# A change to a kernel

A Trainium2 kernel in Tile for eight cores. Each change is traced through the code before it is run; then its result is given, and at the end why.

## The reference

~~~python
import math
import jax, jax.numpy as jnp
from jax import lax
import numpy as np
D_MODEL = 2048
BATCH = 1
SEQ = 256
DEPTH = 2
N_HEADS = 8
N_KV_HEADS = 2
HEAD_DIM = 128
GQA_GROUP = N_HEADS // N_KV_HEADS
ATTN_WIDTH = N_HEADS * HEAD_DIM
KV_WIDTH = N_KV_HEADS * HEAD_DIM
Q_BLOCK = 128
ROPE_THETA = 10000.0
ROPE_PAIRS = HEAD_DIM // 4
N_FOURIER_GROUPS = 8
FOURIER_GROUP_CH = 128
FOURIER_WIDTH = N_FOURIER_GROUPS * FOURIER_GROUP_CH
OFF_Q = 0
OFF_K = OFF_Q + ATTN_WIDTH
OFF_V = OFF_K + KV_WIDTH
OFF_F = OFF_V + KV_WIDTH
OFF_GA = OFF_F + FOURIER_WIDTH
OFF_GF = OFF_GA + D_MODEL
IN_WIDTH = OFF_GF + D_MODEL
D_FF = 5632
CONV_W = 3
N_META = 16
GRID_W = 64
NORM_EPS = 1e-6
kernel_name = "hybrid_gqa_fourier_convffn_encoder"
def _rmsnorm(x, g):
    xf = x.astype(jnp.float32)
    y = xf * lax.rsqrt(jnp.mean(xf * xf, axis=-1, keepdims=True) + NORM_EPS)
    return (y * g.astype(jnp.float32)).astype(x.dtype)
def _rope_half(x, cos, sin):
    x1, x2 = jnp.split(x, 2, axis=-1)
    c = cos[:, None, :]
    s = sin[:, None, :]
    return jnp.concatenate([x1 * c - x2 * s, x1 * s + x2 * c], axis=-1)
def _rope_2d(x, cos_r, sin_r, cos_c, sin_c):
    half = HEAD_DIM // 2
    return jnp.concatenate([_rope_half(x[..., :half], cos_r, sin_r),
                            _rope_half(x[..., half:], cos_c, sin_c)], axis=-1)
def _attend_block(qb, k, v):
    scale = 1.0 / math.sqrt(HEAD_DIM)
    s = jnp.einsum('bqkgd,bskd->bkgqs', qb, k, preferred_element_type=jnp.float32) * scale
    p = jax.nn.softmax(s, axis=-1).astype(v.dtype)
    return jnp.einsum('bkgqs,bskd->bqkgd', p, v)
def _dwconv3_centred(u, w, b):
    up = jnp.pad(u, ((0, 0), (1, 1), (0, 0)))
    return up[:, :-2] * w[0] + up[:, 1:-1] * w[1] + up[:, 2:] * w[2] + b
def setup_float32(seed: int = 0) -> dict:
    key = jax.random.key(0)
    ks = jax.random.split(key, 16)
    f32 = jnp.float32
    n = lambda k, shape, fan_in: jax.random.normal(k, shape, f32) * (fan_in ** -0.5)
    return {
        "x": jax.random.normal(ks[0], (BATCH, SEQ, D_MODEL), f32),
        "meta_tokens": jax.random.normal(ks[1], (N_META, D_MODEL), f32),
        "norm_mix": 1.0 + 0.05 * jax.random.normal(ks[2], (DEPTH, D_MODEL), f32),
        "norm_ffn": 1.0 + 0.05 * jax.random.normal(ks[3], (DEPTH, D_MODEL), f32),
        "w_in": n(ks[4], (DEPTH, D_MODEL, IN_WIDTH), D_MODEL),
        "b_gate": 0.02 * jax.random.normal(ks[5], (DEPTH, 2 * D_MODEL), f32),
        "q_norm": 1.0 + 0.05 * jax.random.normal(ks[6], (DEPTH, HEAD_DIM), f32),
        "k_norm": 1.0 + 0.05 * jax.random.normal(ks[7], (DEPTH, HEAD_DIM), f32),
        "w_attn_br": n(ks[8], (DEPTH, ATTN_WIDTH, D_MODEL), ATTN_WIDTH),
        "w_four": n(ks[9], (DEPTH, FOURIER_WIDTH, D_MODEL), FOURIER_WIDTH),
        "w_out": n(ks[10], (DEPTH, D_MODEL, D_MODEL), D_MODEL),
        "w_up": n(ks[11], (DEPTH, D_MODEL, 2 * D_FF), D_MODEL),
        "w_conv": n(ks[12], (DEPTH, CONV_W, D_FF), CONV_W),
        "b_conv": 0.02 * jax.random.normal(ks[13], (DEPTH, D_FF), f32),
        "w_down": n(ks[14], (DEPTH, D_FF, D_MODEL), D_FF),
    }
def reference_float32(x, meta_tokens, norm_mix, norm_ffn, w_in, b_gate, q_norm, k_norm,
              w_attn_br, w_four, w_out, w_up, w_conv, b_conv, w_down):
    B, n_tok, D = x.shape
    ROWS = n_tok // GRID_W
    L = n_tok + N_META
    n_blocks = n_tok // Q_BLOCK
    f32 = jnp.float32
    rows = jnp.repeat(jnp.arange(ROWS, dtype=f32), GRID_W)
    cols = jnp.tile(jnp.arange(GRID_W, dtype=f32), ROWS)
    zeros_meta = jnp.zeros((N_META,), f32)
    pos_r = jnp.concatenate([zeros_meta, rows])
    pos_c = jnp.concatenate([zeros_meta, cols])
    inv_freq = 1.0 / (ROPE_THETA ** (jnp.arange(ROPE_PAIRS, dtype=f32) / ROPE_PAIRS))
    ang_r = pos_r[:, None] * inv_freq[None, :]
    ang_c = pos_c[:, None] * inv_freq[None, :]
    cos_r, sin_r = jnp.cos(ang_r).astype(x.dtype), jnp.sin(ang_r).astype(x.dtype)
    cos_c, sin_c = jnp.cos(ang_c).astype(x.dtype), jnp.sin(ang_c).astype(x.dtype)
    meta = jnp.broadcast_to(meta_tokens.astype(x.dtype)[None], (B, N_META, D))
    h_stream = jnp.concatenate([meta, x], axis=1)
    for i in range(DEPTH):
        h = _rmsnorm(h_stream, norm_mix[i])
        proj = h @ w_in[i]
        q = proj[..., OFF_Q:OFF_K].reshape(B, L, N_HEADS, HEAD_DIM)
        k = proj[..., OFF_K:OFF_V].reshape(B, L, N_KV_HEADS, HEAD_DIM)
        v = proj[..., OFF_V:OFF_F].reshape(B, L, N_KV_HEADS, HEAD_DIM)
        f = proj[..., OFF_F:OFF_GA]
        gates = proj[..., OFF_GA:] + b_gate[i]
        g_attn = jax.nn.sigmoid(gates[..., :D])
        g_four = jax.nn.sigmoid(gates[..., D:])
        q = _rope_2d(_rmsnorm(q, q_norm[i]), cos_r, sin_r, cos_c, sin_c)
        k = _rope_2d(_rmsnorm(k, k_norm[i]), cos_r, sin_r, cos_c, sin_c)
        q = q.reshape(B, L, N_KV_HEADS, GQA_GROUP, HEAD_DIM)
        o_meta = _attend_block(q[:, :N_META], k, v).reshape(B, N_META, ATTN_WIDTH)
        q_blocks = q[:, N_META:].reshape(B, n_blocks, Q_BLOCK, N_KV_HEADS, GQA_GROUP, HEAD_DIM)
        q_blocks = jnp.moveaxis(q_blocks, 1, 0)
        o_real = lax.map(lambda qb: _attend_block(qb, k, v), q_blocks)
        o_real = jnp.moveaxis(o_real, 0, 1).reshape(B, n_tok, ATTN_WIDTH)
        attn = jnp.concatenate([o_meta, o_real], axis=1)
        a_br = attn @ w_attn_br[i]
        fg = f.reshape(B, L, N_FOURIER_GROUPS, FOURIER_GROUP_CH).astype(jnp.float32)
        fr = jnp.fft.fft2(fg, axes=(1, 3), norm="ortho").real.astype(x.dtype)
        s_br = fr.reshape(B, L, FOURIER_WIDTH) @ w_four[i]
        merged = g_attn * a_br + g_four * s_br
        h_stream = h_stream + merged @ w_out[i]
        h2 = _rmsnorm(h_stream, norm_ffn[i])
        up = h2 @ w_up[i]
        u_gate = _dwconv3_centred(up[..., :D_FF], w_conv[i], b_conv[i])
        u_val = up[..., D_FF:]
        h_stream = h_stream + (jax.nn.silu(u_gate) * u_val) @ w_down[i]
    return h_stream[:, N_META:]
_drawn_inputs = setup_float32
def setup_float32(seed=0):
    import zlib
    import numpy as np
    out = dict(_drawn_inputs(seed))
    spreads = {}
    factors = {'b_gate': 8.0, 'q_norm': 8.0, 'k_norm': 8.0, 'b_conv': 4.121}
    for name, (base, spread) in spreads.items():
        noise = np.random.default_rng([zlib.crc32(name.encode()), seed]).standard_normal(out[name].shape)
        drawn = base * np.exp(spread * noise) if base else spread * noise
        out[name] = __import__('jax').numpy.asarray(drawn.astype(out[name].dtype))
    for name, factor in factors.items():
        out[name] = (out[name] * factor).astype(out[name].dtype)
    return out
def setup_inputs():
    return {k: jnp.asarray(v).astype(jnp.bfloat16) for k, v in setup_float32(0).items()}
def reference(**inputs):
    out = reference_float32(**{k: v.astype(jnp.float32) for k, v in inputs.items()})
    return jax.tree.map(lambda v: v.astype(jnp.bfloat16), out)
~~~

## The kernel

This version passes the check below. Parts that the changes do not touch are left out, as marked.

~~~python
from contextlib import ExitStack
import numpy as np
import concourse.bass as bass
from concourse import mybir
from concourse.masks import make_identity
BF = mybir.dt.bfloat16
FH = mybir.dt.float16
F32 = mybir.dt.float32
AF = mybir.ActivationFunctionType
OP = mybir.AluOpType
AX = mybir.AxisListType
E = mybir.EngineType
L = 272
D = 2048
EPS = 1e-6
ALL = ("core_a", "core_b", "hbm")
KT = [(0, 128), (128, 128), (256, 16)]
NMAX = 146
RNG = [
    dict(win=[(0, 146), (146, 272)], mid=[(0, 146), (146, 272)], out=[(0, 145), (145, 272)]),
    dict(win=[(0, 145), (145, 272)], mid=[(15, 145), (145, 272)], out=[(16, 144), (144, 272)]),
]
LOADS_IN_FLIGHT = 3
def input_shard_spec():
    return {
        "w_attn_br": (None, None, ALL),
        "w_four": (None, None, ALL),
        "w_out": (None, None, ALL),
        "w_down": (None, None, ALL),
        "norm_ffn": (None, ALL),
        "w_conv": (None, None, ALL),
        "b_conv": (None, ALL),
    }
def _constants():
    rows = np.concatenate([np.zeros(16), np.repeat(np.arange(4), 64)])
    cols = np.concatenate([np.zeros(16), np.tile(np.arange(64), 4)])
# ... lines 37 to 58 left out
def kernel(tc, ins, outs):
# ... lines 60 to 77 left out
    ):
# ... lines 79 to 81 left out
        def psum(name="b"):
            return pp.tile([128, 512], F32, name=name, tag="b")
        def grid(p, k, n):
            return p[:, 0:k * n].rearrange("p (k n) -> p k n", k=k)
        blank = cp.tile([128, 128], BF, name="blank")
        dve.memset(blank[:], 0.0)
        def warm(k):
            p = psum("warm")
            for _ in range(k):
                pe.matmul(p[:, 0:128], blank[:], blank[:], start=True, stop=True)
        warm(30)
        full = cp.tile([128, 144], F32, name="full")
        rot = cp.tile([128, 2 * L], FH, name="rot")
        dft = cp.tile([128, 256 + 4 * L], FH, name="dft")
        tail = cp.tile([128, 2 * L], FH, name="tail")
        xt = sta.tile([128, 2, D], BF, name="xt")
        xm = sta.tile([16, D], BF, name="xm")
        x, meta = ins["x"], ins["meta_tokens"]
        vr0 = cp.tile([16, 128], BF, name="vr0")
        xm2 = sta.tile([128, 256], BF, name="xm2")
# ... lines 102 to 108 left out
        idb = cp.tile([128, 128], BF, name="idb")
        make_identity(nc, idb[:])
        pool.memset(tail[:], 0.0)
        W = {n: wp.tile([128, k, c], BF, name=n) for n, k, c in (
# ... lines 113 to 116 left out
        def load(dst, src, flight=LOADS_IN_FLIGHT):
            i = sp.dma_start(out=dst, in_=src)
            for dep in ([loads[-flight]] if len(loads) >= flight else []) + [hold.pop() for _ in hold[:]]:
                tc.add_manual_dep(i.ins, dep.ins.name,
                                  mybir.DependencyInfo(mybir.DependencyClass.Sync, mybir.DependencyReason.DATA),
                                  reason="loads in flight")
            loads.append(i)
        def cols(l, name, src, off, n, base=0, flight=LOADS_IN_FLIGHT):
            t = W[name]
            kk = src.shape[1] // 128
            step = 8 if n < 200 else 4 if n < 300 else 2
            for k0 in range(0, kk, step):
                load(t[:, k0:k0 + step, base:base + n],
                     src[l, k0 * 128:(k0 + step) * 128, bass.ds(off, n)].rearrange("(k p) c -> p k c", p=128), flight)
        wi, wu, wd = ins["w_in"], ins["w_up"], ins["w_down"]
        vr1 = cp.tile([18, 128], BF, name="vr1")
        vr2 = cp.tile([88, 64], BF, name="vr2")
        AC = [ap.tile([128, 6 * NMAX], BF, name=f"ac{i}") for i in range(2)]
        xo = AC[0][:, 0:512].rearrange("p (t c) -> p t c", t=2)
        xmo = AC[1][0:16, 0:256]
        def load_kv(l):
            load(W["kv"][:], wi[l, bass.ds(pid * 256, 256), 1024:1536].rearrange("(k p) c -> p k c", p=128))
        def load_qf(l):
            cols(l, "q", wi, pid * 128, 128)
            cols(l, "f", wi, pid * 128 + 1536, 128)
        def load_branches(l):
            cols(l, "gf", wi, pid * 256 + 4608, 256)
            cols(l, "ga", wi, pid * 256 + 2560, 256)
            cols(l, "wf", ins["w_four"], 0, 256)
            cols(l, "wa", ins["w_attn_br"], 0, 256)
            cols(l, "wo", ins["w_out"], 0, 256)
        def load_up(l, part):
            if part == 0:
                cols(l, "G0", wu, pid * 704, 256)
            else:
                cols(l, "GV", wu, pid * 704 + 256, 448, flight=4)
                cols(l, "GV", wu, pid * 704 + 5632, 448, base=448, flight=4)
                cols(l, "V0", wu, pid * 704 + 448 + 5632, 256)
        def load_down(l):
            for r in range(8):
                load(W["d"][:, 5 * r:5 * r + 5], wd[l, r * 704:r * 704 + 640].rearrange("(k p) c -> p k c", p=128))
            for i in range(2):
                load(W["d"][64 * i:64 * i + 64, 40:44], wd[l].rearrange("(i t x) c -> t x i c", t=2, x=704)[i, 640:704])
# ... lines 160 to 163 left out
        idh = cp.tile([128, 128], FH, name="idh")
        oneb = cp.tile([128, 128], BF, name="oneb")
        ones128 = cp.tile([128, 128], BF, name="ones128")
        one8 = cp.tile([8, 128], F32, name="one8")
        one32 = cp.tile([128, 128], F32, name="one32")
        epsb = cp.tile([128, 1], F32, name="epsb")
        dummy = cp.tile([128, 1], F32, name="dummy")
        ss = ap.tile([128, 4], F32, name="ss")
# ... lines 172 to 176 left out
        def load_vectors():
            for l in range(2):
                for g in range(2):
                    r = 4 * l + 2 * g
                    pool.dma_start(out=vr1[r:r + 2, :],
                                 in_=ins["b_gate"][l, bass.ds(pidp * 256 + 2048 * g, 256)].rearrange("(k p) -> k p", p=128))
            pool.dma_start(out=vr1[8:10, :], in_=ins["q_norm"][:, :])
            pool.dma_start(out=vr1[10:12, :], in_=ins["k_norm"][:, :])
            pool.dma_start(out=vr1[12:16, :], in_=ins["norm_ffn"][:, :].rearrange("l (k p) -> (l k) p", p=128))
            pool.dma_start(out=vr1[16:18, :], in_=ins["norm_mix"][1, bass.ds(pidp * 256, 256)].rearrange("(k p) -> k p", p=128))
        def load_own():
            pool.dma_start(out=vr2[0:66, :], in_=ins["w_conv"][:, :, :].flatten().rearrange("(r c) -> r c", c=64))
            pool.dma_start(out=vr2[66:88, :], in_=ins["b_conv"][:, :].flatten().rearrange("(r c) -> r c", c=64))
            pool.dma_start(out=xo, in_=x[0, :, bass.ds(pidp * 256, 256)].rearrange("(t p) c -> p t c", p=128))
            pool.dma_start(out=xmo, in_=meta[:, bass.ds(pidp * 256, 256)])
# ... lines 192 to 195 left out
        cl = lambda i, s: cl2[:, i, s] if i < 2 else cl3[:, s]
        def preload(func):
            act.activation(out=dummy[:], in_=epsb[:], func=func)
        g0 = cp.tile([128, 16], F32, name="g0")
# ... lines 200 to 203 left out
        h0 = ap.tile([128, 16, L], FH, name="h0")
        junk = [sta.tile([128, D], BF, name=f"junk{i}") for i in range(2)]
# ... lines 206 to 231 left out
        XT = [(xt[:, 0], 128, 16, 0), (xt[:, 1], 128, 144, 1), (xm, 16, 0, 2)]
# ... lines 233 to 237 left out
        rp = ap.tile([128, L], F32, name="rp")
        rpi = ap.tile([128, L], F32, name="rpi")
        cc_ = ap.tile([128, L], F32, name="cc_")
        dgs = [cp.tile([128, 128], F32, name=f"dg32{i}") for i in range(3)]
        def scale_rows():
            dve.tensor_tensor(out=ss[:, 0:1], in0=ss[:, 0:1], in1=ss[:, 3:4], op=OP.add)
            for i in range(3):
                sel = id32 if i < 2 else full[:, 128:144]
                dve.tensor_scalar(out=dgs[i][:, 0:128 if i < 2 else 16], in0=sel, scalar1=ss[:, i:i + 1], scalar2=None,
                                  op0=OP.mult)
        def first_scale():
            p = psum("prp")
            for s, n, o, i in XT:
                pe.matmul(p[:, o:o + n], one32[:], dgs[i][:, 0:n], start=True, stop=True)
            act.activation(out=cc_[:], in_=p[:, 0:L], func=AF.Abs_reciprocal_sqrt, scale=1.0 / D, bias=epsb[:])
            dve.tensor_scalar(out=rpi[:], in0=p[:, 0:L], scalar1=1.0 / D, scalar2=EPS, op0=OP.mult, op1=OP.add)
            dve.tensor_tensor(out=rpi[:], in0=rpi[:], in1=cc_[:], op=OP.mult)
        def vectors():
            psv2 = psum("psv2")
            pe.matmul(psv2[:, 0:18], vr1[:], idb[0:18, 0:18], start=True, stop=True)
            dve.tensor_copy(out=vec[:], in_=psv2[:, 0:18])
            dve.tensor_scalar(out=vec[:, 0:8], in0=vec[:, 0:8], scalar1=0.5, scalar2=None, op0=OP.mult)
            dve.tensor_scalar(out=vec[:, 8:10], in0=vec[:, 8:10], scalar1=float(128 ** -0.5), scalar2=None, op0=OP.mult)
        vec = cp.tile([128, 18], F32, name="vec")
        cw = cp.tile([128, 8, 6], F32, name="cw")
        def small_late():
            psc = psum("psc")
            idg = idb[0:88, 0:88].rearrange("p (g b) -> p g b", b=11)
            pe.matmul(grid(psc, 8, 6)[0:64], vr2[:], idg[:, :, 0:11:2], start=True, stop=True)
            pe.matmul(grid(psc, 8, 6)[64:128, :, 0:5], vr2[:], idg[:, :, 1:11:2], start=True, stop=True)
            dve.tensor_copy(out=cw[0:64], in_=grid(psc, 8, 6)[0:64])
            dve.tensor_copy(out=cw[64:128, :, 0:5], in_=grid(psc, 8, 6)[64:128, :, 0:5])
            for j in range(2):
                p = psum("pr")
                for n, o, i in ((128, 16, 0), (128, 144, 1), (16, 0, 2)):
                    src_ = xmo[:, j * 128:(j + 1) * 128] if n == 16 else xo[:, i, j * 128:(j + 1) * 128]
                    pe.matmul(p[:, o:o + n], src_, idb[:n, :n], start=True, stop=True)
                act.copy(out=hs[:, j], in_=p[:, 0:L])
        hs = ap.tile([128, 2, L], F32, name="hs")
        gr = ap.tile([128, 2, L], F32, name="gr")
        st_pool.__exit__(None, None, None)
        lp = stack.enter_context(tc.sbuf_pool(name="late", bufs=1, reuse_waits="tile"))
        sets = [[ap.tile([128, 17 * 145 if (i, j) == (2, 0) else 16 * NMAX], BF, name=f"set{i}{j}") for j in range(2)]
                for i in range(3)]
        kvr = [ap.tile([128, 16 * NMAX], BF, name="kvr"), sets[2][0]]
        late = [ap.tile([128, 2048 + 128 * i], BF, name=f"late{i}") for i in range(2)]
        ssr = [ap.tile([8, NMAX], F32, name=f"ssr{i}") for i in range(6)]
        AG = "R p f -> S p R f"
        groups = [list(range(8))]
        def slots(t, n, dt=BF, base=0):
            v = t[:] if dt == BF else t[:].bitcast(dt)
            return v[:, base:base + 8 * n].rearrange("p (r f) -> p r f", r=8)
        def f32t(name):
            return lp.tile([128, 2 * NMAX], F32, name=name, tag="f", bufs=8)
        def b16t(name, dt=BF):
            return lp.tile([128, 2 * NMAX], dt, name=name, tag="h", bufs=5)
        def v2(t, n):
            return t[:, 0:2 * n].rearrange("p (k n) -> p k n", k=2)
        def bc2(t, a, b):
            return t[:, a:b].unsqueeze(1).to_broadcast([128, 2, b - a])
        hv = h0[:].rearrange("p k n -> p (k n)")
        U = [hv[:, i * 548:(i + 1) * 548].rearrange("p (k n) -> p k n", k=2) for i in range(3)]
        vb = hv[:, 1644:3276].bitcast(BF).rearrange("p (k n) -> p k n", k=6)
        ZB = [hv[:, 3276 + 292 * i:3276 + 292 * (i + 1)].bitcast(BF) for i in range(3)]
        qk = lp.tile([128, 2, 384], FH, name="qk")
        vf = lp.tile([128, 2, 384], BF, name="vf")
        A = lp.tile([128, 3, 256], BF, name="A")
        V = lp.tile([128, 3, 128], BF, name="V")
        es_ = [lp.tile([128, 3, NMAX], FH, name=f"e{i}") for i in range(2)]
        def clear():
            pool.memset(qk[:, :, L:384], 0.0)
            pool.memset(vf[:, :, L:384], 0.0)
            for i in range(2):
                pool.memset(es_[i][:, 2], 0.0)
        rope = lp.tile([128, 2, 2, L], FH, name="rope")
        hs16 = gr[:, 0].bitcast(FH).rearrange("p (k n) -> p k n", k=2)
        class Exchange:
            def __init__(self, cc):
                self.cc, self.n = cc, 0
            def sem(self):
                self.n += 1
                return self.cc.sems[self.n - 1]
            def send(self, dst, src, pattern=AG, kind="repeat", sem=None):
                s = sem or self.sem()
                self.cc.remote_dma_broadcast_einops(dst, src, remote_sem=s, **{kind: pattern})
                return s, dst
            def wait(self, token, *more):
                self.cc.wait_inc(token[0], 16 * (1 + len(more)), acquire=[token[1]] + [t[1] for t in more])
        def gains(gcol, rng):
            a, b = rng
            for j in range(2):
                pool.tensor_scalar(out=gr[:, j, a:b], in0=rp[:, a:b], scalar1=vec[:, gcol + j:gcol + j + 1], scalar2=None,
                                   op0=OP.mult)
        def norm_send(ex, rng, buf):
            a, b = rng
            n = b - a
            pay = b16t("pay", FH)
            sq = b16t("sq")
            s = ex.sem()
            dst = [slots(buf, n, FH, base=8 * n * j) for j in range(2)]
            sent = []
            def piece(j):
                dve.tensor_tensor(out=v2(pay, n)[:, j], in0=hs[:, j, a:b], in1=gr[:, j, a:b], op=OP.mult)
                act.activation(out=v2(sq, n)[:, j], in_=hs[:, j, a:b], func=AF.Square)
                sent.append(ex.send(dst[j], v2(pay, n)[:, j], sem=s))
            def stats(sbuf):
                p = psum("pss")
                for j in range(2):
                    pe.matmul(p[:, 0:n], oneb[:], v2(sq, n)[:, j], start=j == 0, stop=j == 1)
                st = lp.tile([1, NMAX], F32, name="st", tag="st", bufs=2)
                dve.tensor_copy(out=st[:, 0:n], in_=p[0:1, 0:n])
                t = ex.send(sbuf[:, 0:n], st[:, 0:n], "R p f -> S (R p) f", sem=s)
                return dst, sbuf, sent + [t]
            stats.piece = piece
            stats.kv = lambda h: kv_part(ex, h, n, lambda j: v2(pay, n)[:, j],
                                         [hv[:, 1644:], late[0][:].bitcast(FH)])
            return stats
        def norm_recv(ex, rng, token):
            a, b = rng
            n = b - a
            ex.wait(*token[2])
            p = psum("pss2")
            pe.matmul(p[:, 0:n], one8[:], token[1][:, 0:n], start=True, stop=True)
            done = act.activation(out=rp[:, a:b], in_=p[:, 0:n], func=AF.Abs_reciprocal_sqrt, bias=epsb[:])
            dve.tensor_tensor(out=cc_[:, a:b], in0=rp[:, a:b], in1=rpi[:, a:b], op=OP.mult)
            dve.scalar_tensor_tensor(out=rpi[:, a:b], in0=p[:, 0:n], scalar=EPS, in1=rp[:, a:b], op0=OP.add, op1=OP.mult)
            return done
        def mm16(dst, w, m0, rhs, mw=128):
            for k in range(16):
                pe.matmul(dst, w[:, k, m0:m0 + mw], rhs(k), start=k == 0, stop=k == 15)
        def kv_part(ex, h, n, rhs, kvs, first=None):
            ps_ = [psum("pk0"), psum("pk1")]
            src = kvs[h][:, 0:16 * n].rearrange("p (s f) -> p s f", s=8)
            for g, p in enumerate(ps_):
                for i in range(2):
                    for j in range(2):
                        m0 = 256 * i + 128 * g
                        pe.matmul(grid(p, 2, n)[:, i], W["kv"][:, j, m0:m0 + 128], rhs(j), start=j == 0, stop=j == 1)
            for g, p in enumerate(ps_):
                if first if first is not None else g == 0:
                    dve.tensor_copy(out=src[:, 4 * g], in_=p[:, 0:2 * n])
                else:
                    act.copy(out=src[:, 4 * g], in_=p[:, 0:2 * n])
            for g in (0, 4):
                last = dve.tensor_copy(out=src[:, g + 1:g + 4], in_=src[:, g].unsqueeze(1).to_broadcast([128, 3, 2 * n]))
            ready[h] = last
            return ex.send(slots(kvr[h], 2 * n, FH), src, "R p S f -> S p R f", "rearrange")
        kvt, ready = {}, {}
        def layer(l, ex, hin, arrive):
            win, mid, outr = RNG[l]["win"], RNG[l]["mid"], RNG[l]["out"]
            def rotary():
                for i in range(2):
                    gq = vec[:, 8 + 2 * i + l:9 + 2 * i + l]
                    dve.tensor_scalar(out=rope[:, 0, i], in0=cosT, scalar1=gq, scalar2=None, op0=OP.mult)
                for i in range(2):
                    dve.tensor_scalar(out=rope[:, 1, i], in0=sinT, scalar1=vec[:, 8 + 2 * i + l:9 + 2 * i + l], scalar2=None,
                                       op0=OP.mult)
            qf, kf = qk[:, 0], qk[:, 1]
            th, gp_ = {}, {}
            def gate_mm(name, h, j):
                a, b = mid[h]
                n = b - a
                if j == 0:
                    gp_[name, h] = psum("pg")
                mm16(grid(gp_[name, h], 2, n)[:, j], W[name], j * 128, lambda k: hin(h, k, a - win[h][0], n))
            def gate_out(name, h):
                a, b = mid[h]
                n = b - a
                t = f32t("tg")
                dve.tensor_tensor(out=v2(t, n), in0=grid(gp_[name, h], 2, n), in1=bc2(cc_, a, b), op=OP.mult)
                o = lp.tile([128, 2 * NMAX], FH, name="th", tag="th", bufs=4)
                for jj in range(2):
                    col = 4 * l + (2 if name == "gf" else 0) + jj
                    act.activation(out=v2(o, n)[:, jj], in_=v2(t, n)[:, jj], func=AF.Tanh, scale=0.5, bias=vec[:, col:col + 1])
                th[name, h] = o
            def gate(name, h, j):
                gate_mm(name, h, j)
                if j == 1:
                    late_out.append((name, h))
            late_out = []
            def flush():
                while late_out:
                    gate_out(*late_out.pop(0))
            wp_ = {}
            def project(h, name):
                a, b = win[h]
                n = b - a
                pair = "qk" if name in "qk" else "vf"
                j = pair.index(name)
                if (pair, h) not in wp_:
                    wp_[pair, h] = psum("p" + pair)
                p = grid(wp_[pair, h], 2, n)
                if name in "kv":
                    s_, t = kvt[l, h]
                    if name == "k":
                        ex.wait((s_, t))
                    for R in range(8):
                        pe.matmul(p[:, j], idh[:], t[:, R, n * (name == "v"):n * (name == "v") + n], start=R == 0,
                                  stop=R == 7)
                else:
                    mm16(p[:, j], W[name], 0, lambda k: hin(h, k, 0, n))
            def project_out(h, name):
                a, b = win[h]
                n = b - a
                pair = "qk" if name in "qk" else "vf"
                j = pair.index(name)
                p = grid(wp_[pair, h], 2, n)
                if pair == "vf":
                    dve.tensor_tensor(out=vf[:, j, a:b], in0=p[:, j], in1=cc_[:, a:b], op=OP.mult)
                elif name == "k":
                    t = f32t("tqk")
                    dve.tensor_tensor(out=v2(t, n), in0=p, in1=bc2(cc_, a, b), op=OP.mult)
                    sq = b16t("sqq")
                    act.activation(out=sq[:, 0:2 * n], in_=t[:, 0:2 * n], func=AF.Square)
                    t1 = f32t("t1")
                    pool.tensor_tensor(out=v2(t1, n), in0=v2(t, n), in1=rope[:, 0, :, a:b], op=OP.mult)
                    t2 = f32t("t2")
                    for src in (0, 32, 64, 96):
                        dst, eng = src ^ 32, pool if src == 96 else dve
                        eng.tensor_tensor(out=v2(t2, n)[dst:dst + 32], in0=v2(t, n)[src:src + 32],
                                          in1=rope[src:src + 32, 1, :, a:b], op=OP.mult)
                    return t, sq, t1, t2
            def proj(h, name):
                project(h, name)
                return project_out(h, name)
            def qk_norm(h, state):
                a, b = win[h]
                n = b - a
                t, sq, t1, t2 = state
                ps = psum("pqs")
                pe.matmul(ps[:, 0:2 * n], ones128[:], sq[:, 0:2 * n], start=True, stop=True)
                rs = f32t("rsq")
                act.activation(out=rs[:, 0:2 * n], in_=ps[:, 0:2 * n], func=AF.Abs_reciprocal_sqrt, bias=epsb[:])
                dve.tensor_tensor(out=t2[:, 0:2 * n], in0=t1[:, 0:2 * n], in1=t2[:, 0:2 * n], op=OP.add)
                dve.tensor_tensor(out=qk[:, :, a:b], in0=v2(t2, n), in1=v2(rs, n), op=OP.mult)
            def channels():
                pa = [psum("pa0"), psum("pa1")]
                for i in range(3):
                    pe.matmul(pa[i // 2][:, (i % 2) * 256:(i % 2) * 256 + 256], vf[:, 1, i * 128:(i + 1) * 128], cs, start=True,
                              stop=True)
                act.copy(out=A[:, 0:2].rearrange("p t c -> p (t c)"), in_=pa[0][:, 0:512])
                dve.tensor_copy(out=A[:, 2], in_=pa[1][:, 0:256])
            def values_T():
                pv = psum("pv")
                for i in range(3):
                    pe.matmul(pv[:, i * 128:(i + 1) * 128], vf[:, 0, i * 128:(i + 1) * 128], idb[:], start=True, stop=True)
                act.copy(out=V[:].rearrange("p t c -> p (t c)"), in_=pv[:, 0:384])
            def fourier():
                pf = psum("pf")
                for i in range(3):
                    for s in range(2):
                        pe.matmul(pf[:, 0:L], A[:, i, s * 128:(s + 1) * 128], cl(i, s), start=(i == 0 and s == 0),
                                  stop=(i == 2 and s == 1))
                fr = b16t("fr")
                act.copy(out=fr[:, 0:L], in_=pf[:, 0:L])
                return ex.send(slots(sets[1][0], L), fr[:, 0:L])
            def scores(h):
# ... lines 495 to 497 left out
                for o, m in qt:
                    p = psum("ps")
                    pe.matmul(p[:, 0:L], qf[:, o:o + 128], kf[:, 0:L], start=True, stop=True)
                    mx = lp.tile([128, 1], F32, name="mx", tag="mx", bufs=4)
                    dve.tensor_reduce(out=mx[:], in_=p[:, 0:L], axis=AX.X, op=OP.max)
                    d = lp.tile([128, 128], FH, name="dgh", tag="dgh", bufs=4)
# ... lines 504 to 520 left out
            def values(h, e, base):
                a, b = mid[h]
                n = b - a
                po = psum("po")
                for i in range(3):
                    pe.matmul(grid(po, 2, n)[:, 1], oneb[:], e[:, i, 0:n], start=i == 0, stop=i == 2)
                for i in range(3):
                    pe.matmul(grid(po, 2, n)[:, 0], V[:, i], e[:, i, 0:n], start=i == 0, stop=i == 2)
                rc = f32t("rc")
                dve.reciprocal(out=rc[:, 0:n], in_=grid(po, 2, n)[:, 1])
                at = b16t("at")
                dve.tensor_tensor(out=at[:, 0:n], in0=grid(po, 2, n)[:, 0], in1=rc[:, 0:n], op=OP.mult)
                return ex.send(slots(sets[1][1], n, base=base), at[:, 0:n])
            busy = False
            units = lambda *gh: [(g, h, j) for g, h in gh for j in range(2)]
            def fills(k):
                for _ in range(min(k, len(fill))):
                    gate(*fill.pop(0))
                if not busy:
                    flush()
            if l == 0:
# ... lines 542 to 560 left out
                project_out(0, "f")
                proj(1, "f")
                st = [proj(0, "k"), proj(1, "k")]
                load_own()
                pool.tensor_copy(out=rp[:], in_=cc_[:])
                channels()
                qk_norm(0, st[0])
                qk_norm(1, st[1])
                preload(AF.Exp)
                proj(0, "v")
                proj(1, "v")
                tf = fourier()
                fill = units(("gf", 0), ("ga", 0), ("gf", 1), ("ga", 1))
                plan = (0, 1, 1, 2, 2)
            else:
                rotary()
                arrive[0]()
                proj(0, "q")
                arrive[1]()
                proj(0, "f")
                s0 = proj(0, "k")
                fill = units(("gf", 0), ("ga", 0), ("gf", 1), ("ga", 1))
                proj(0, "v")
                qk_norm(0, s0)
                arrive[2]()
                proj(1, "f")
                proj(1, "q")
                s1 = proj(1, "k")
                fills(1)
                channels()
                proj(1, "v")
                qk_norm(1, s1)
                tf = fourier()
                preload(AF.Exp)
                plan = (1, 1, 1, 0, 2)
            fills(plan[0])
# ... lines 597 to 600 left out
            es = [weights_T(0, sc[0]), weights_T(1, sc[1])]
            n0 = mid[0][1] - mid[0][0]
            flush()
            ta = [values(0, es[0], 0)]
            busy = False
            fills(plan[2])
            ta.append(values(1, es[1], 8 * n0))
            if l == 0:
                small_late()
            fills(plan[3])
            ex.wait(tf)
            ts_ = {}
            def branch_f(h):
                a, b = mid[h]
                n = b - a
                p = psum("psb")
                for j in range(2):
                    for R in range(8):
                        pe.matmul(grid(p, 2, n)[:, j], W["wf"][:, R, j * 128:(j + 1) * 128], tf[1][:, R, a:b], start=R == 0,
                                  stop=R == 7)
                return p
            def branch_a(h, pf_):
                a, b = mid[h]
                n = b - a
                ts = f32t("ts")
                dve.scalar_tensor_tensor(out=ts[:, 0:2 * n], in0=th["gf", h][:, 0:2 * n], scalar=1.0, in1=pf_[:, 0:2 * n],
                                         op0=OP.add, op1=OP.mult)
                ex.wait(ta[h])
                tt = f32t("tt")
                mg = b16t("mg")
                dst = [slots(sets[2][h], n, base=8 * n * j) for j in range(2)]
                s, sent = ex.sem(), []
                for j in range(2):
                    p = psum("pab")
                    for R in range(8):
                        pe.matmul(p[:, 0:n], W["wa"][:, R, j * 128:(j + 1) * 128], ta[h][1][:, R, :], start=R == 0,
                                  stop=R == 7)
                    dve.scalar_tensor_tensor(out=v2(tt, n)[:, j], in0=v2(th["ga", h], n)[:, j], scalar=1.0,
                                             in1=p[:, 0:n], op0=OP.add, op1=OP.mult)
                    dve.tensor_tensor(out=v2(mg, n)[:, j], in0=v2(tt, n)[:, j], in1=v2(ts, n)[:, j], op=OP.add)
                    sent.append(ex.send(dst[j], v2(mg, n)[:, j], sem=s))
                return dst, sent
            pf0 = branch_f(0)
            tb = [branch_a(0, pf0)]
            gains(12 + 2 * l, mid[0])
            pf1 = branch_f(1)
            fills(plan[4])
            def wo(h):
                a, b = mid[h]
                n = b - a
                ex.wait(*tb[h][1])
                send = norm_send(ex, mid[h], sets[0][h])
                for j in range(2):
                    p = psum("pwo")
                    mm16(p[:, 0:n], W["wo"], j * 128, lambda k: tb[h][0][k % 2][:, k // 2])
                    dve.scalar_tensor_tensor(out=hs[:, j, a:b], in0=p[:, 0:n], scalar=0.5, in1=hs[:, j, a:b],
                                             op0=OP.mult, op1=OP.add)
                    send.piece(j)
                return send
            c0 = wo(0)
            fills(1)
            if l == 0:
                for i in range(3):
                    pool.memset(U[i][:, :, 0:L + 2:L + 1], 0.0)
            preload(AF.Abs_reciprocal_sqrt)
            tcn = [c0(ssr[2 * l])]
            fills(8)
            tb.append(branch_a(1, pf1))
            gains(12 + 2 * l, mid[1])
            def pays(h):
                a, b = mid[h]
                n = b - a
                return lambda k: tcn[h][0][k % 2][:, k // 2]
            def conv(h, i, pn, ys):
                oa, ob = outr[h]
                u = U[i // 2][:pn, i % 2]
                c = lambda t: cw[:pn, 3 * l + t, i:i + 1]
                y = v2(ys, ob - oa)[:pn, i % 2]
                act.activation(out=y, in_=u[:, oa + 1:ob + 1], func=AF.Identity, scale=c(1), bias=cw[:pn, 6 + l, i:i + 1])
                dve.scalar_tensor_tensor(out=y, in0=u[:, oa:ob], scalar=c(0), in1=y, op0=OP.mult, op1=OP.add)
                dve.scalar_tensor_tensor(out=y, in0=u[:, oa + 2:ob + 2], scalar=c(2), in1=y, op0=OP.mult, op1=OP.add)
            zs, acs = {}, {}
            abuf = [[sets[1][0], sets[1][1], sets[2][0]], [sets[2][1], late[0], late[1]]]
            def up_mm(h, *tiles):
                n = mid[h][1] - mid[h][0]
                p = psum("pup")
                for j, (w, c) in enumerate(tiles):
                    mm16(grid(p, len(tiles), n)[:, j], W[w], c, pays(h))
                return grid(p, len(tiles), n)
            def up_gate(h, i, between=None):
                a, b = mid[h]
                m = outr[h][1] - outr[h][0]
                g2 = up_mm(h, *(("G0", 0), ("G0", 128)) if i == 0 else (("GV", 256 * i - 256), ("GV", 256 * i - 128)))
                y = f32t("y")
                z = zs[h, i] = ZB[i]
                if i < 2:
                    dve.tensor_tensor(out=U[i][:, :, a + 1:b + 1], in0=g2, in1=bc2(cc_, a, b), op=OP.mult)
                    conv(h, 2 * i, 128, y)
                    conv(h, 2 * i + 1, 128, y)
                    act.activation(out=v2(z, m), in_=v2(y, m), func=AF.Silu)
                else:
                    dve.tensor_tensor(out=U[2][:, 0, a + 1:b + 1], in0=g2[:, 0], in1=cc_[:, a:b], op=OP.mult)
                    dve.tensor_tensor(out=U[2][0:64, 1, a + 1:b + 1], in0=g2[0:64, 1], in1=cc_[0:64, a:b], op=OP.mult)
                    dve.tensor_tensor(out=vb[0:64, 0, a:b], in0=g2[64:128, 1], in1=cc_[64:128, a:b], op=OP.mult)
                    for k, pn in ((4, 128), (5, 64)):
                        conv(h, k, pn, y)
                        act.activation(out=v2(z, m)[:pn, k % 2], in_=v2(y, m)[:pn, k % 2], func=AF.Silu)
            def up_val(h, t, *tiles):
                a, b = mid[h]
                n = b - a
                oa, ob = outr[h]
                m = ob - oa
                v = up_mm(h, *tiles)
                k = len(tiles)
                for lo, d0, t0 in ((0, 64, t), (64, 0, t + 1)):
                    dve.tensor_tensor(out=vb[d0:d0 + 64, t0:t0 + k, a:b], in0=v[lo:lo + 64],
                                      in1=cc_[lo:lo + 64, a:b].unsqueeze(1).to_broadcast([64, k, n]), op=OP.mult)
                ac = AC[h][:, t * m:(t + 2) * m]
                a2 = ac.rearrange("p (k n) -> p k n", k=2)
                if k == 2:
                    dve.tensor_tensor(out=a2, in0=v2(zs[h, t // 2], m), in1=vb[:, t:t + 2, oa:ob], op=OP.mult)
                else:
                    z = v2(zs[h, 2], m)
                    dve.tensor_tensor(out=a2[:, 0], in0=z[:, 0], in1=vb[:, 4, oa:ob], op=OP.mult)
                    for d0 in (0, 64):
                        ready["ac"] = dve.tensor_tensor(out=a2[d0:d0 + 64, 1], in0=z[0:64, 1], in1=vb[0:64, 5, oa:ob],
                                                        op=OP.mult)
                if t == 0:
                    acs[h] = (ex.sem(), [])
                buf = abuf[h][t // 2]
                dsts = [(buf[:, 0:16 * m], ac)]
                if t == 4:
                    dsts = [(buf[:, 0:8 * m], ac[:, 0:m]), (buf[0:64, 9 * m:17 * m], ac[0:64, m:2 * m]),
                            (buf[64:128, 8 * m:16 * m], ac[64:128, m:2 * m])]
                for dst, src in dsts:
                    acs[h][1].append(ex.send(dst.rearrange("p (r f) -> p r f", r=8), src, sem=acs[h][0]))
            def second_wo():
                c1.append(wo(1))
            def second_stats():
                tcn.append(c1[0](ssr[2 * l + 1]))
            def up(h, *between):
                up_gate(h, 0)
                up_gate(h, 1)
                for f in between[0:1]:
                    f()
                up_gate(h, 2)
                for f in between[1:2]:
                    f()
                up_val(h, 0, ("GV", 512), ("GV", 640))
                up_val(h, 2, ("GV", 768), ("V0", 0))
                up_val(h, 4, ("V0", 128))
            c1 = []
            warm(10)
            norm_recv(ex, mid[0], tcn[0])
            preload(AF.Silu)
            up(0, second_wo, second_stats)
            preload(AF.Abs_reciprocal_sqrt)
            norm_recv(ex, mid[1], tcn[1])
            preload(AF.Silu)
            if l == 1:
                pool.tensor_copy(out=hs16, in_=hs[:])
            else:
                for h in range(2):
                    gains(16, outr[h])
            up(1)
            preload(AF.Abs_reciprocal_sqrt)
            def hidden(h, R, t):
                m = outr[h][1] - outr[h][0]
                if t == 5:
                    return abuf[h][2][:, (9 + 2 * R) * m:(10 + 2 * R) * m]
                return acs[h][1][t // 2][1][:, R, (t % 2) * m:(t % 2) * m + m]
            KS = [(5 * R + t, R, t) for t0 in ((0, 1), (2, 3), (4,)) for R in range(8) for t in t0]
            KS += [(40 + i, i, 5) for i in range(4)]
            if l == 0:
                tk = []
                load_kv(1)
                for h, (a, b) in enumerate(outr):
                    n = b - a
                    ex.wait(*acs[h][1])
                    send = norm_send(ex, (a, b), sets[0][h])
                    for j in range(2):
                        p = psum("pd")
# ... lines 783 to 791 left out
                return tk, e0
            def down_t(h, c, cn, dst):
                p = psum("pdt")
                a, b = outr[h]
                for i, (k, R, t) in enumerate(KS):
                    pe.matmul(p[:, 0:cn], hidden(h, R, t), W["d"][:, k, c:c + cn], start=i == 0, stop=i == 43)
                    if i == 0:
                        for j in range(2):
                            lo, hi = max(c, 128 * j), min(c + cn, 128 * j + 128)
                            if lo < hi:
                                pe.matmul(p[:, lo - c:hi - c], hs16[:, j, a:b], idh[:, lo - 128 * j:hi - 128 * j],
                                          start=False, stop=False)
                ot = b16t("ot")
                dve.tensor_copy(out=ot[:, 0:cn], in_=p[:, 0:cn])
                return ex.send(dst, ot[:, 0:cn])
            def store(h, *tokens):
                for t in tokens:
                    ex.wait(t)
                sp.dma_start(out=out[0, h * 128:(h + 1) * 128, :].rearrange("p (r c) -> p r c", r=8),
                             in_=slots(sets[0][h], 256))
            ex.wait(*acs[0][1])
            o0 = down_t(0, 0, 256, slots(sets[0][0], 256))
            ex.wait(*acs[1][1])
            last1 = slots(sets[0][1], 256)
            o1 = down_t(1, 0, 192, last1[:, :, 0:192])
            store(0, o0)
            o2 = down_t(1, 192, 64, last1[:, :, 192:256])
            store(1, o1, o2)
        shared = [t[:] for i in range(3) for t in sets[i]] + [t[:] for t in ssr] + [t[:] for t in late + kvr[0:1]]
        with tc.collective(replica_groups=groups, shared_outs=shared, sems=30) as cc:
            load_vectors()
            ex = Exchange(cc)
            w0 = RNG[0]["win"]
            tk, last = layer(0, ex, lambda h, k, o, n: h0[:, k, w0[h][0] + o:w0[h][0] + o + n], None)
            hold.append(ready["ac"])
            load_qf(1)
            load_branches(1)
            load_up(1, 0)
            load_up(1, 1)
            load_down(1)
            def hin(h, k, o, n):
                return tk[h][0][k % 2][:, k // 2, o:o + n]
            arrive = [lambda: norm_recv(ex, RNG[1]["win"][0], tk[0]),
                      lambda: (tk.append(last(ssr[5])), kvt.update({(1, 1): last.kv(1)})),
                      lambda: norm_recv(ex, RNG[1]["win"][1], tk[1])]
            layer(1, ex, hin, arrive)
~~~

## The check

Each version is built for the chip and then run in the instruction-level simulator with its race detector on. The run must end, and the outputs must be finite and agree with the reference within bounds. A version can fail by a data race, a semaphore race, a deadlock, NaN or inf, wrong values, a read of memory that it has not written, or a refusal by the build. The simulator fills memory that was never written with NaN and refuses most reads of bytes that still belong to an earlier tile. Tile gives a tile its slot at its first write; tiles of one tag take their slots in the order in which the code first writes them, while other ready work may be reordered; a deadlock over slots is found when the kernel is built.

## Change 1, to the kernel above

~~~diff
--- before.py
+++ after.py
@@ -333,21 +333,20 @@
             n = b - a
             pay = b16t("pay", FH)
             sq = b16t("sq")
-            s = ex.sem()
             dst = [slots(buf, n, FH, base=8 * n * j) for j in range(2)]
             sent = []
             def piece(j):
                 dve.tensor_tensor(out=v2(pay, n)[:, j], in0=hs[:, j, a:b], in1=gr[:, j, a:b], op=OP.mult)
                 act.activation(out=v2(sq, n)[:, j], in_=hs[:, j, a:b], func=AF.Square)
-                sent.append(ex.send(dst[j], v2(pay, n)[:, j], sem=s))
+                sent.append(ex.send(dst[j], v2(pay, n)[:, j]))
             def stats(sbuf):
                 p = psum("pss")
                 for j in range(2):
                     pe.matmul(p[:, 0:n], oneb[:], v2(sq, n)[:, j], start=j == 0, stop=j == 1)
                 st = lp.tile([1, NMAX], F32, name="st", tag="st", bufs=2)
                 dve.tensor_copy(out=st[:, 0:n], in_=p[0:1, 0:n])
-                t = ex.send(sbuf[:, 0:n], st[:, 0:n], "R p f -> S (R p) f", sem=s)
-                return dst, sbuf, sent + [t]
+                t = ex.send(sbuf[:, 0:n], st[:, 0:n], "R p f -> S (R p) f")
+                return dst, sbuf, sent, t
             stats.piece = piece
             stats.kv = lambda h: kv_part(ex, h, n, lambda j: v2(pay, n)[:, j],
                                          [hv[:, 1644:], late[0][:].bitcast(FH)])
@@ -355,7 +354,7 @@
         def norm_recv(ex, rng, token):
             a, b = rng
             n = b - a
-            ex.wait(*token[2])
+            ex.wait(token[3])
             p = psum("pss2")
             pe.matmul(p[:, 0:n], one8[:], token[1][:, 0:n], start=True, stop=True)
             done = act.activation(out=rp[:, a:b], in_=p[:, 0:n], func=AF.Abs_reciprocal_sqrt, bias=epsb[:])
@@ -365,6 +364,9 @@
         def mm16(dst, w, m0, rhs, mw=128):
             for k in range(16):
                 pe.matmul(dst, w[:, k, m0:m0 + mw], rhs(k), start=k == 0, stop=k == 15)
+        def half16(dst, w, m0, i, rhs):
+            for R in range(8):
+                pe.matmul(dst, w[:, 2 * R + i, m0:m0 + 128], rhs(R), start=(i, R) == (0, 0), stop=(i, R) == (1, 7))
         def kv_part(ex, h, n, rhs, kvs, first=None):
             ps_ = [psum("pk0"), psum("pk1")]
             src = kvs[h][:, 0:16 * n].rearrange("p (s f) -> p s f", s=8)
@@ -574,16 +576,19 @@
                 plan = (0, 1, 1, 2, 2)
             else:
                 rotary()
-                arrive[0]()
-                proj(0, "q")
+                arrive[0](0)
+                project(0, "q")
+                arrive[0](1)
                 arrive[1]()
                 proj(0, "f")
                 s0 = proj(0, "k")
                 fill = units(("gf", 0), ("ga", 0), ("gf", 1), ("ga", 1))
                 proj(0, "v")
                 qk_norm(0, s0)
-                arrive[2]()
-                proj(1, "f")
+                arrive[2](0)
+                project(1, "f")
+                arrive[2](1)
+                project_out(1, "f")
                 proj(1, "q")
                 s1 = proj(1, "k")
                 fills(1)
@@ -605,8 +610,6 @@
             busy = False
             fills(plan[2])
             ta.append(values(1, es[1], 8 * n0))
-            if l == 0:
-                small_late()
             fills(plan[3])
             ex.wait(tf)
             ts_ = {}
@@ -629,7 +632,7 @@
                 tt = f32t("tt")
                 mg = b16t("mg")
                 dst = [slots(sets[2][h], n, base=8 * n * j) for j in range(2)]
-                s, sent = ex.sem(), []
+                sent = []
                 for j in range(2):
                     p = psum("pab")
                     for R in range(8):
@@ -638,7 +641,7 @@
                     dve.scalar_tensor_tensor(out=v2(tt, n)[:, j], in0=v2(th["ga", h], n)[:, j], scalar=1.0,
                                              in1=p[:, 0:n], op0=OP.add, op1=OP.mult)
                     dve.tensor_tensor(out=v2(mg, n)[:, j], in0=v2(tt, n)[:, j], in1=v2(ts, n)[:, j], op=OP.add)
-                    sent.append(ex.send(dst[j], v2(mg, n)[:, j], sem=s))
+                    sent.append(ex.send(dst[j], v2(mg, n)[:, j]))
                 return dst, sent
             pf0 = branch_f(0)
             tb = [branch_a(0, pf0)]
@@ -648,24 +651,28 @@
             def wo(h):
                 a, b = mid[h]
                 n = b - a
-                ex.wait(*tb[h][1])
                 send = norm_send(ex, mid[h], sets[0][h])
-                for j in range(2):
-                    p = psum("pwo")
-                    mm16(p[:, 0:n], W["wo"], j * 128, lambda k: tb[h][0][k % 2][:, k // 2])
-                    dve.scalar_tensor_tensor(out=hs[:, j, a:b], in0=p[:, 0:n], scalar=0.5, in1=hs[:, j, a:b],
-                                             op0=OP.mult, op1=OP.add)
-                    send.piece(j)
+                ps_ = [psum("pwo0"), psum("pwo1")]
+                for i in range(2):
+                    ex.wait(tb[h][1][i])
+                    for j in range(2):
+                        half16(ps_[j][:, 0:n], W["wo"], j * 128, i, lambda R: tb[h][0][i][:, R])
+                        if i == 1:
+                            dve.scalar_tensor_tensor(out=hs[:, j, a:b], in0=ps_[j][:, 0:n], scalar=0.5, in1=hs[:, j, a:b],
+                                                     op0=OP.mult, op1=OP.add)
+                            send.piece(j)
                 return send
+            if l == 0:
+                small_late()
             c0 = wo(0)
             fills(1)
             if l == 0:
                 for i in range(3):
                     pool.memset(U[i][:, :, 0:L + 2:L + 1], 0.0)
-            preload(AF.Abs_reciprocal_sqrt)
             tcn = [c0(ssr[2 * l])]
             fills(8)
             tb.append(branch_a(1, pf1))
+            preload(AF.Abs_reciprocal_sqrt)
             gains(12 + 2 * l, mid[1])
             def pays(h):
                 a, b = mid[h]
@@ -690,11 +697,25 @@
             def up_gate(h, i, between=None):
                 a, b = mid[h]
                 m = outr[h][1] - outr[h][0]
-                g2 = up_mm(h, *(("G0", 0), ("G0", 128)) if i == 0 else (("GV", 256 * i - 256), ("GV", 256 * i - 128)))
+                if i == 0:
+                    n = b - a
+                    ps_ = [psum("pu0"), psum("pu1")]
+                    for c in range(2):
+                        ex.wait(tcn[h][2][c])
+                        for j in range(2):
+                            half16(ps_[j][:, 0:n], W["G0"], 128 * j, c, lambda R: tcn[h][0][c][:, R])
+                    norm_recv(ex, mid[h], tcn[h])
+                    preload(AF.Silu)
+                else:
+                    g2 = up_mm(h, ("GV", 256 * i - 256), ("GV", 256 * i - 128))
                 y = f32t("y")
                 z = zs[h, i] = ZB[i]
                 if i < 2:
-                    dve.tensor_tensor(out=U[i][:, :, a + 1:b + 1], in0=g2, in1=bc2(cc_, a, b), op=OP.mult)
+                    if i == 0:
+                        for j in range(2):
+                            dve.tensor_tensor(out=U[0][:, j, a + 1:b + 1], in0=ps_[j][:, 0:n], in1=cc_[:, a:b], op=OP.mult)
+                    else:
+                        dve.tensor_tensor(out=U[i][:, :, a + 1:b + 1], in0=g2, in1=bc2(cc_, a, b), op=OP.mult)
                     conv(h, 2 * i, 128, y)
                     conv(h, 2 * i + 1, 128, y)
                     act.activation(out=v2(z, m), in_=v2(y, m), func=AF.Silu)
@@ -751,18 +772,15 @@
                 up_val(h, 4, ("V0", 128))
             c1 = []
             warm(10)
-            norm_recv(ex, mid[0], tcn[0])
-            preload(AF.Silu)
             up(0, second_wo, second_stats)
             preload(AF.Abs_reciprocal_sqrt)
-            norm_recv(ex, mid[1], tcn[1])
-            preload(AF.Silu)
-            if l == 1:
-                pool.tensor_copy(out=hs16, in_=hs[:])
-            else:
-                for h in range(2):
-                    gains(16, outr[h])
-            up(1)
+            def next_gains():
+                if l == 1:
+                    pool.tensor_copy(out=hs16, in_=hs[:])
+                else:
+                    for h in range(2):
+                        gains(16, outr[h])
+            up(1, next_gains)
             preload(AF.Abs_reciprocal_sqrt)
             def hidden(h, R, t):
                 m = outr[h][1] - outr[h][0]
@@ -818,7 +836,7 @@
             o2 = down_t(1, 192, 64, last1[:, :, 192:256])
             store(1, o1, o2)
         shared = [t[:] for i in range(3) for t in sets[i]] + [t[:] for t in ssr] + [t[:] for t in late + kvr[0:1]]
-        with tc.collective(replica_groups=groups, shared_outs=shared, sems=30) as cc:
+        with tc.collective(replica_groups=groups, shared_outs=shared, sems=48) as cc:
             load_vectors()
             ex = Exchange(cc)
             w0 = RNG[0]["win"]
@@ -831,7 +849,13 @@
             load_down(1)
             def hin(h, k, o, n):
                 return tk[h][0][k % 2][:, k // 2, o:o + n]
-            arrive = [lambda: norm_recv(ex, RNG[1]["win"][0], tk[0]),
-                      lambda: (tk.append(last(ssr[5])), kvt.update({(1, 1): last.kv(1)})),
-                      lambda: norm_recv(ex, RNG[1]["win"][1], tk[1])]
+            def come(h):
+                def step(i):
+                    if i == 0:
+                        for t in tk[h][2]:
+                            ex.wait(t)
+                    else:
+                        norm_recv(ex, RNG[1]["win"][h], tk[h])
+                return step
+            arrive = [come(0), lambda: (tk.append(last(ssr[5])), kvt.update({(1, 1): last.kv(1)})), come(1)]
             layer(1, ex, hin, arrive)
~~~

### Trace

1. The diff in order.
 - `norm_send`: the shared `s` goes; two payload sends and the stats send take one semaphore each; the token becomes `(dst, sbuf, sent, t)`.
 - `norm_recv`: waits `token[3]` only.
 - `half16`: new, eight matmuls over weight rows `2*R+i`.
 - Layer 1 start: `arrive[0]` and `arrive[2]` take a step number; `project` stands apart from `project_out`.
 - `small_late()` moves from before `fills(plan[3])` to just before `c0 = wo(0)`.
 - `branch_a`: one semaphore per half `j`.
 - `wo`: two banks `pwo0`, `pwo1`, one wait per half; one preload moves.
 - `up_gate(h, 0)`: own banks `pu0`, `pu1`, payload waits, then `norm_recv` inside.
 - `next_gains` becomes the `between` function of `up(1)`.
 - `sems` 30 to 48; `come`.

2. Do 48 semaphores suffice? `Exchange.sem` takes the next index without return. Six norm sends run (mid twice per layer, out twice in layer 0), each from 1 to 3: +12. Four `branch_a` calls, each from 1 to 2: +4. The earlier version fitted in 30, hidden sends included, so the new total is at most 46. The Trainium skill's overview gives 256 semaphores per core, of which some are reserved. This closes.

3. Is each semaphore waited with the right amount? `wait(token)` with one token waits 16, as for `tf` and `ta[h]`, which are single sends. Now each payload, stats and merge send has its own semaphore and one wait: `ex.wait(tb[h][1][i])`, `ex.wait(tcn[h][2][c])`, `ex.wait(token[3])`, and the loop in `come`. No semaphore carries two sends in these places, so no other increment can meet such a wait. `acs` still shares one and is waited in full.

4. Who waits for the payload that `norm_recv` used to cover? For mid: `up_gate(h, 0)` is the first reader of `tcn[h][0]`; it waits both halves before their matmuls, and `up_gate(h, 1)`, `up_val` follow. For the layer input: `arrive[0](0)` waits both halves of `tk[0]` before `project(0, "q")`, and `arrive[2](0)` those of `tk[1]` before `project(1, "f")`. `tk[1]` is appended by `arrive[1]`, earlier. Gate fills come after. Whether the omitted end of layer 0 uses tokens cannot be seen; its visible return is `tk, e0`.

5. Does `half16` compute the same sum? `mm16` pairs row k with `[k % 2][:, k // 2]`. For i=0, R=0..7 gives rows 0,2,..14 with half 0; for i=1, rows 1,3,..15 with half 1. `start` at (0,0), `stop` at (1,7). First trip: i=0, j=0 opens `pwo0`; j=1 opens `pwo1`; i=1 continues each. Two groups are open at once. The PSUM page says a second opening matmul clears the bits of its whole bank over the written quadrants; `psum()` allots [128, 512] F32, 2 KiB, so each group has its own bank. `pu0`/`pu1` likewise. The sums agree.

6. Is `project(0, "q")` missing its `project_out`? For "q" neither branch of `project_out` is taken: it is not pair `vf` and not "k". Nothing is lost. `project(0,"q")` does not read `cc_`; "f" does in `project_out(1, "f")`, after `arrive[2](1)`. `proj(0, "f")` comes after `arrive[0](1)`.

7. Does `small_late` still write `hs` and `cw` in time? `hs` is first read in `wo(0)`'s `scalar_tensor_tensor`, one statement later; `cw` first in `conv`. Between the old and new place, `branch_f`, `branch_a(0)` and `gains` read `rp`, `vec`, `th`, not `hs`. The sources `xo`, `xmo` lie in `AC`, overwritten only in `up_val`. In order.

8. Is `rp`/`cc_` ready where used? `norm_recv(ex, mid[0], tcn[0])` now sits between the `pu` matmuls and the multiply by `cc_[:, a:b]`, so U[0] sees the new scale. For `up(1)`, `norm_recv` of mid[1] runs in `up_gate(1, 0)`; `next_gains` runs after `up_gate(1, 1)`, so `gains(16, outr[h])` reads both new ranges of `rp`. In layer 1 `hs16` overwrites `gr[:, 0]` after `wo(1)`'s pieces in `up(0)`, and before `down_t`. Names: `g2` is unset only for i=0, where it is not read.

9. Can a remote write reach a buffer still being read, now that waits are split? A send into `sets[0][0]` in `wo(0)` comes from `piece`, which depends on the i=1 matmuls and so on both halves of `tb[0]` from every core. A core sends those after `th["ga", 0]`, hence after its gate matmuls on half 0. `acs[0]` into `sets[1][0]`: every core's mid payload follows its `branch_f(1)` matmuls on TensorE, and the TensorE page states that MATMULs start and complete in program order. `sets[1][1]`: `up_val` comes after `second_wo`, which waits both halves of `tb[1]`; each is sent after its `wa` matmuls. `sets[2][1]` for `acs[1]`: `up_gate(1,0)` waits both payload pieces; piece 1 follows the last read in `wo(1)`. `kvr[1]` in layer 1: `arrive[0]` with all three waits still precedes `arrive[1]`. Ordered.

10. Could the finer waits deadlock or the slots starve? Every wait names sends that the same program issues earlier: `tcn[0]` with stats from `c0(...)` before `up(0)`, `tcn[1]` in `second_stats` before `up(1)`. Banks live around `wo(0)`: `pf1`, at most a pending gate bank, `pwo0`, `pwo1`, later `pss`. `pf1` needs `th["gf", 1]`, whose gate units come from `fills(plan[4])` before `wo(0)`. In `up_gate(h,0)` three tiles live: `pu0`, `pu1`, `pss2`. The bank count is in omitted lines, but this stays well under eight. Tag "h" gets the same tiles in the same order. No cycle appears.

11. Are the operands legal? The new vector multiply takes one PSUM input and `cc_` from SBUF; the matmuls write up to 146 columns in one bank. The moved preloads write only `dummy`.

12. The riskiest new access is the read of `tcn[h][0][c]` before the stats arrive, closed by `ex.wait(tcn[h][2][c])` directly before it. No fault was found, so the forecast is that the version passes; the rest is the omitted lines.

Verdict before the run: it passes the check (chance of passing: 85 in 100).

### Result

The version passed the check.

## Why change 1 passed

A near version gave wrong values:

~~~text
AssertionError: relative error 7.053262e-02 > 2e-2
assert 0.07053261677035069 < 0.02
~~~

From that version to this one:

~~~diff
--- before.py
+++ after.py
@@ -775,10 +775,11 @@
             up(0, second_wo, second_stats)
             preload(AF.Abs_reciprocal_sqrt)
-            if l == 1:
-                pool.tensor_copy(out=hs16, in_=hs[:])
-            else:
-                for h in range(2):
-                    gains(16, outr[h])
-            up(1)
+            def next_gains():
+                if l == 1:
+                    pool.tensor_copy(out=hs16, in_=hs[:])
+                else:
+                    for h in range(2):
+                        gains(16, outr[h])
+            up(1, next_gains)
             preload(AF.Abs_reciprocal_sqrt)
             def hidden(h, R, t):
~~~

The change moves `norm_recv(ex, mid[h], tcn[h])` into `up_gate(h, 0)`, so the second half's `rp[:, a:b]` is rewritten only inside `up(1)`. In layer 0 `gains(16, outr[h])` reads `rp` for both halves and fills `gr`, by which `norm_send` scales layer 1's payload. Its new place, `up(1, next_gains)`, keeps it right: `between[0:1]` runs after `up_gate(1, 0)`.

The near version calls `gains` before `up(1)`. Columns 146 to 271 of `rp` then still hold the mixing scale from `pool.tensor_copy(out=rp[:], in_=cc_[:])`. `norm_recv` later sets `rpi` to the inverse of the new `rp`, and the next `cc_ = rp * rpi` assumes a payload carrying that new `rp`. Those columns are off by old over new `rp`: finite, plausible and wrong, which fits `relative error 7.053262e-02 > 2e-2`. Both accesses are ordered by Tile, in the wrong code order, so no race is reported. The layer 1 branch, `hs16`, depends only on `hs` and is likely harmless either way. Tile tracks the dependencies of tile accesses, so a read of a tile that only its own core writes gets the last write that precedes it in code order.

On a chip. No chip run of this version is shown, and a pass in the simulator leaves that open.

The trace in hindsight. The forecast was right, and step 8 decided it: "`gains(16, outr[h])` reads both new ranges of `rp`", which is exactly what the near version lacks. Recounted: 12 + 4 added semaphores give at most 46 of 48, and six gate units are reached by `plan[4]` (layer 0: the plan alone; layer 1: five from the plan and one from the separate `fills(1)`), provided the omitted lines run `plan[1]`. Step 9 is thin: `wait_inc` executes nothing here and holds this core's later accesses to the acquired buffers, so "`up_val` comes after `second_wo`" is ordered through the `wo(1)` matmuls on TensorE, and relies on Tile keeping that code order. The same goes for `kvr[1]`: the waits of `arrive[0]` do not hold the send in `arrive[1]`, which is ordered only through the earlier matmuls that read `tk[0]`. Step 10's bank count rests on left-out lines. The pass settles the semaphore, slot and bank doubts for the checker only.

To carry over. When a change moves the write of a running scale such as `rp` later, check every later reader of that buffer, especially one that spans several column ranges, and confirm it still follows the write for each range.
